# A change to a kernel

A Trainium2 kernel in Tile for eight cores. Each change is traced through the code before it is run; then its result is given, and at the end why.

## The inputs

From the reference program:

~~~python
D_MODEL = 2048
BATCH = 1
SEQ = 256
DEPTH = 1
A_HEAD_DIM = 128
A_WIDTH = D_MODEL // 2
A_HEADS = A_WIDTH // A_HEAD_DIM
A_CHUNK = 64
B_HEAD_DIM = 128
B_WIDTH = D_MODEL // 2
B_HEADS = B_WIDTH // B_HEAD_DIM
Q_BLOCK = 128
D_FF = -(-(8 * D_MODEL) // (3 * 256)) * 256
N_IN = 4 * A_WIDTH + 3 * B_WIDTH + B_HEADS + 2 * D_MODEL
RMS_EPS = 1e-6
CHUNK = 64
N_META = 16
D_RWKV = 1024
RWKV_HEAD = 64
N_RWKV_HEADS = D_RWKV // RWKV_HEAD
D_DECAY_LORA = 64
D_AAA_LORA = 64
D_CONV = 1024
CONV_GROUP = 64
CONV_WIDTH = 3
LNX_EPS = 64e-5
RW_COLS = 4 * D_RWKV + D_DECAY_LORA + D_AAA_LORA
CV_COLS = 4 * D_CONV
IN_COLS = RW_COLS + CV_COLS
D_MIX = D_RWKV + D_CONV
_drawn_inputs = setup_float32
def setup_float32(seed=0):
    out = dict(first_inputs(seed))
    for name, value in second_inputs(seed + 1).items():
        if name != "x":
            out[name + "_2"] = value
    return out
def setup_float32(seed=0):
    import zlib
    import numpy as np
    out = dict(_drawn_inputs(seed))
    spreads = {}
    factors = {'hgrn_norm_w': 4.455,
     'norm_mix_post': 2.983,
     'norm_ffn_pre': 3.057,
     'norm_ffn_post': 13.102,
     'w_lora_up_2': 5.448,
     'a0_2': 7.629,
     'k_k_2': 200.0,
     'k_a_2': 5.451,
     'lnx_g_2': 19.465,
     'lnx_b_2': 200.0,
     'b_fox_f': 5.033}
    for name, (base, spread) in spreads.items():
        noise = np.random.default_rng([zlib.crc32(name.encode()), seed]).standard_normal(out[name].shape)
        drawn = base * np.exp(spread * noise) if base else spread * noise
        out[name] = __import__('jax').numpy.asarray(drawn.astype(out[name].dtype))
    for name, factor in factors.items():
        out[name] = (out[name] * factor).astype(out[name].dtype)
    return out
def setup_inputs():
    return {k: jnp.asarray(v).astype(jnp.bfloat16) for k, v in setup_float32(0).items()}
~~~

## The kernel

This version passes the check below. Parts that the changes do not touch are left out, as marked.

~~~python
import numpy as np
import ml_dtypes
import concourse.bass as bass
from concourse import mybir
bf = mybir.dt.bfloat16
f32 = mybir.dt.float32
AF = mybir.ActivationFunctionType
OP = mybir.AluOpType
AX = mybir.AxisListType
G = [list(range(8))]
EPS = 1e-6
LNX_EPS = 64e-5
DEC = float(np.exp(-0.5))
def input_shard_spec():
    A = ("core_a", "core_b", "hbm")
    return {
        "w_up_a": (None, None, A),
        "w_up_b": (None, None, A),
        "w_o": (None, None, A),
        "w_ffn_down": (None, None, A),
        "w_out_2": (None, None, A),
        "b_fox_f": (None, A),
# ... lines 23 to 59 left out
def kernel(tc, ins, outs):
    nc = tc.nc
    V, S, T, PL, SY = nc.vector, nc.scalar, nc.tensor, nc.gpsimd, nc.sync
# ... lines 63 to 65 left out
    def act(out, in_, func, **kw):
        return S.activation(out, in_, func, **kw)
    def hold(dma, trig):
        tc.add_manual_dep(dma.ins, trig.ins.name, mybir.DependencyInfo(mybir.DependencyClass.Sync, mybir.DependencyReason.DATA), reason="load")
    def group(*dsts, stream=None):
        kw = {} if stream is None else dict(stream=stream)
        return tc.collective(replica_groups=G, shared_outs=list(dsts), sems=len(dsts), **kw)
    def send(cc, i, dst, src, to="S p R f"):
        n = cc.remote_dma_broadcast_einops(dst, src, remote_sem=cc.sems[i], repeat="R p f -> " + to)
        cc.wait_inc(cc.sems[i], n, acquire=[dst])
        return cc.last_trigger
    turn = [0]
    def exchange(dst, src):
        turn[0] ^= 1
        with group(dst, stream="ab"[turn[0]]) as cc:
            return send(cc, 0, dst, src)
    with tc.sbuf_pool(name="sb", bufs=1) as SB, tc.psum_pool(name="pp", bufs=1) as PP:
        R0, R1, R2 = 0, 45120, 45120 + 24576
        RT = R2 + 45056
        RM = RT + 4 * 8192 + 8704
        KO = RM + 28672
        cur = {}
        def at(name, shape, dt, off):
            return SB.tile(shape, dt, name=name, offset=off)
        def bump(region, name, shape, dt):
            sz = int(np.prod(shape[1:])) * (2 if dt == bf or dt == mybir.dt.int16 else 4)
            sz = (sz + 31) // 32 * 32
            base, lim = {"RM": (RM, KO), "KO": (KO, 212832), "B2": (R1, RT), "HG": (R2 + 32768, RT), "T1": (RM + 12288, KO), "B3": (RM, KO), "FB": (RT + 24576, RT + 32768)}[region]
            o = cur.get(region, base)
            assert o + sz <= lim, (name, region, o + sz - lim)
            cur[region] = o + sz
            return SB.tile(shape, dt, name=name, offset=o)
        ring = {"ps": (0, 1, 2, 3, 4), "pj": (5, 6, 7)}
        nxt = {}
        def bank(tag):
            if tag[0] == "b":
                return tag
            nxt[tag] = (nxt.get(tag, -1) + 1) % len(ring[tag])
            return "b%d" % ring[tag][nxt[tag]]
        def ps(name="ps", tag="ps"):
            return PP.tile([128, 512], f32, name=name, tag=bank(tag), bufs=1)
        def psb(name="psb", tag="ps"):
            return PP.tile([128, 1024], bf, name=name, tag=bank(tag), bufs=1)
# ... lines 109 to 119 left out
        cb = bump("KO", "cb", [128, 896], bf)
# ... lines 121 to 123 left out
        S.dma_start(out=ca[:], in_=c1_d[:])
        S.dma_start(out=cd[:], in_=c3_d[:])
# ... lines 126 to 131 left out
        def vec(name, src, n):
            nonlocal nrow
            (S if nrow < 51 else PL).dma_start(out=(prow1 if nrow < 51 else prow)[nrow : nrow + n, :], in_=src)
            rows[name] = nrow
            nrow += n
# ... lines 137 to 144 left out
        SY.dma_start_transpose(out=xT[:, 0:8, :], in_=ins["x"][0, :, 0:1024])
        SY.dma_start_transpose(out=xT[:, 8:16, :], in_=ins["x"][0, :, 1024:2048])
# ... lines 147 to 166 left out
        A_ORD = (1, 0, 2, 3)
        def load_a(j):
            SY.dma_start(out=wa[:, :, j, :], in_=kp(win[:, bass.ds(pid * 128 + A_ORD[j] * 1024, 128)]))
        def load_b(j):
            SY.dma_start(out=wb[:, :, j * 128 : j * 128 + 128], in_=kp(win[:, bass.ds(pid * 128 + 4096 + j * 1024, 128)]))
        load_a(0)
        SY.dma_start_transpose(out=xo[:], in_=ins["x"][0, :, bass.ds(pid * 256, 256)])
        SY.dma_start_transpose(out=mT[:], in_=ins["meta_tokens_2"][:, :])
# ... lines 175 to 182 left out
        SY.dma_start(out=wg[:, :, 0:256], in_=kp(win[:, bass.ds(pid * 256 + 7176, 256)]))
        SY.dma_start(out=wg[:, :, 256:512], in_=kp(win[:, bass.ds(pid * 256 + 9224, 256)]))
        SY.dma_start(out=wub[:], in_=kp(ins["w_up_b"][0]))
        SY.dma_start(out=wua[:], in_=kp(ins["w_up_a"][0]))
        SY.dma_start(out=w2l[:], in_=kp(ins["w_in_2"][0][:, 4096:4224]))
        wfi = ins["w_ffn_in"][0]
        def load_wf(c, trig, q):
            half, nk, width, off = q % 2, (8, 4)[c], (256, 448)[c], (0, 256)[c]
            k0 = q // 2 * nk
            src = wfi[k0 * 128 : (k0 + nk) * 128, bass.ds(pid * 704 + half * 5632 + off, width)]
            hold(SY.dma_start(out=wfc[c][:, k0 : k0 + nk, half * width : half * width + width], in_=kp(src)), trig)
        ra = bump("KO", "ra", [128, 5 * 128], bf)
        ke, be, ve = (bump("KO", n, [128, 320], bf) for n in ("ke", "be", "ve"))
# ... lines 196 to 205 left out
        def col(name, i=0):
            return (pv1 if rows[name] < 51 else pv)[:, rows[name] + i : rows[name] + i + 1]
        def rsq(out, in_, scale, eps, bias=0.0):
            t = bump_tmp(in_)
            act(t, in_, AF.Ln, scale=scale, bias=eps_ap(eps))
            act(out, t, AF.Exp, scale=-0.5, bias=bias if bias == 0.0 else eps_ap(bias))
        epst = {}
        def eps_ap(v):
            if v not in epst:
                t = bump("KO", "eps%d" % len(epst), [128, 1], f32)
                V.memset(t[:], v)
                epst[v] = t
            return epst[v][:]
        lnt = [bump("KO", "lnt%d" % i, [128, 272], f32) for i in range(2)]
        lni = [0]
        def bump_tmp(in_):
            lni[0] ^= 1
            return lnt[lni[0]][0 : in_.shape[0], 0 : in_.shape[-1]]
# ... lines 224 to 236 left out
        r0 = bump("KO", "r0", [128, 256], f32)
        rsq(r0[:], pS[:, 0:256], 1.0 / 2048, EPS)
        lb = bump("KO", "lb", [128, 3], f32)
        V.tensor_tensor(lb[:, 2:3], col("lb", 1), col("lb", 0), OP.subtract)
        act(lb[:, 2:3], lb[:, 2:3], AF.Exp)
        V.tensor_scalar(lb[:, 2:3], lb[:, 2:3], 1.0, None, OP.add)
        V.reciprocal(lb[:, 0:1], lb[:, 2:3])
        V.tensor_scalar(lb[:, 1:2], lb[:, 0:1], -1.0, 1.0, OP.mult, OP.add)
        def m(name, w=256, dt=f32, n=128):
            return bump("RM", name, [n, w], dt)
        def hg(name, w=256, dt=f32):
            return bump("HG", name, [128, w], dt)
        def proj(w_of, out, N=256, rhs=h):
            for kt in range(16):
                T.matmul(out, w_of(kt), rhs[:, kt, 0:N], start=kt == 0, stop=kt == 15)
        def sigm(out, z, w, L):
            act(L, z, AF.Exp, scale=-1.0)
            act(L, L, AF.Ln, bias=1.0)
            act(out, L, AF.Exp, scale=-1.0)
        pz = ps(tag="pj")
        proj(lambda kt: wa[:, kt, 0, :], pz[:, 0:256])
# ... lines 258 to 265 left out
        V.tensor_scalar(z[:], z[:], -40.0, None, OP.max)
        act(e_[:], z[:], AF.Exp, scale=-1.0)
        act(L[:], e_[:], AF.Ln, bias=1.0)
        act(e_[:], e_[:], AF.Ln, scale=lb[:, 0:1], bias=1.0)
        kk_, b = m("kh"), m("b")
        V.tensor_tensor(e_[:], e_[:], L[:], OP.subtract)
        V.tensor_tensor_scan(b[:], onesf[:], e_[:], 0.0, OP.mult, OP.add)
        V.tensor_tensor(z[:], z[:], L[:], OP.add)
        act(kk_[:], z[:], AF.Exp, scale=-1.0)
        oml = lb[:, 1:2]
        for kt in range(16):
# ... lines 277 to 285 left out
        for t in range(2):
            act(vf[:, t * 128 : t * 128 + 128], pvv[:, t * 256 : t * 256 + 128], AF.Copy, scale=r0c[:, t : t + 1])
            V.scalar_tensor_tensor(ls[:, t : t + 1], pvv[:, t * 256 + 128 : t * 256 + 129], r0c[:, t : t + 1], bfox[:], OP.mult, OP.add)
        lx = m("lx", 4)
        V.tensor_scalar(lx[:, 0:2], ls[:], 0.0, None, OP.min)
        V.scalar_tensor_tensor(lx[:, 2:4], lx[:, 0:2], 2.0, ls[:], OP.mult, OP.subtract)
        act(lx[:, 2:4], lx[:, 2:4], AF.Exp)
        act(lx[:, 2:4], lx[:, 2:4], AF.Ln, bias=1.0)
        V.tensor_tensor(ls[:], lx[:, 0:2], lx[:, 2:4], OP.subtract)
        U = m("U", 256)
        PL.memset(U[:], 1.0)
# ... lines 297 to 308 left out
        Kt, Qt = [], []
        for li, B in enumerate((128, 64, 32, 16)):
            n = 128 // B
            d = hg("d%d" % li)
            b3, d3 = blk(b[:], 2 * B), blk(d[:], 2 * B)
            V.tensor_tensor(d3, b3, b3[:, :, B - 1 : B].broadcast_to([128, n, 2 * B]), OP.subtract)
            act(d3[:, :, 0:B], d3[:, :, 0:B], AF.Exp, scale=-1.0)
            act(d3[:, :, B : 2 * B], d3[:, :, B : 2 * B], AF.Exp)
            kt_, qt_ = hg("kt%d" % li, 256, bf), hg("qt%d" % li, 256, bf)
            k3, q3 = blk(kt_[:], 2 * B), blk(qt_[:], 2 * B)
# ... lines 319 to 346 left out
        P = m("P", 384, bf)
        S.copy(P[:], pl[:, 0:384])
        d = hg("dd")
        d3, b3 = blk(d[:], 16), blk(b[:], 16)
        V.tensor_tensor(d3, b3, b3[:, :, 7:8].broadcast_to([128, 16, 16]), OP.subtract)
        V.tensor_scalar(d[:], d[:], 85.0, -85.0, OP.min, OP.max)
        eq, ek = hg("eq"), hg("ek")
        act(eq[:], d[:], AF.Exp)
        act(ek[:], d[:], AF.Exp, scale=-1.0)
        qd, kd = m("qd", 256, bf), m("kd", 256, bf)
        V.tensor_tensor(qd[:], eq[:], qh[:], OP.mult)
# ... lines 358 to 370 left out
        for t in range(2):
            act(vh[:, t * 128 : t * 128 + 128], pi_[:, t * 128 : t * 128 + 128], AF.Copy, scale=r0c[:, t : t + 1])
        po = ps()
        v0, v1 = vh[:, 0:128], vh[:, 128:256]
# ... lines 375 to 381 left out
        for t in range(2):
            sl_ = slice(t * 256, t * 256 + 256)
            V.tensor_tensor(sc[:, sl_], cm[:, sl_], pc[:, 0:256], OP.subtract)
            T.matmul(psc[:, sl_], qk[:, t * 128 : t * 128 + 128], qk[:, 256:512], start=True, stop=True)
            V.scalar_tensor_tensor(sc[:, sl_], psc[:, sl_], 128.0 ** -0.5, sc[:, sl_], OP.mult, OP.add)
            V.tensor_reduce(mx[:, t : t + 1], sc[:, sl_], AX.X, OP.max, negate=True)
            act(pe[:, sl_], sc[:, sl_], AF.Exp, bias=mx[:, t : t + 1], accum_out=mx[:, 2 + t : 3 + t])
            V.reciprocal(mx[:, 4 + t : 5 + t], mx[:, 2 + t : 3 + t])
            V.tensor_scalar(pe[:, sl_], pe[:, sl_], mx[:, 4 + t : 5 + t], None, OP.mult)
        ptp = psb()
        pairs = [(0, 0), (1, 0), (1, 1)]
        for i, (t, s) in enumerate(pairs):
            T.transpose(ptp[:, i * 128 : i * 128 + 128], pe[:, t * 256 + s * 128 : t * 256 + s * 128 + 128], ident)
        pT = m("pT", 384, bf)
# ... lines 396 to 400 left out
        ob = m("ob", 256, bf)
        S.copy(ob[:], pf[:, 0:256])
        eb = at("eb", [128, 2048], bf, RT + 24576)
        ea = at("ea", [128, 2048], bf, RT + 24576 + 4096)
        e8 = lambda t: t[:].rearrange("p (r f) -> p r f", r=8)
        trb = exchange(e8(eb), ob[:])
# ... lines 407 to 413 left out
        osq = m("osq", 256, bf)
        act(osq[:], po[:, 0:256], AF.Square)
        pr = ps()
        T.matmul(pr[:, 0:256], ones, osq[:], start=True, stop=True)
        rs = gz
        rsq(rs[:], pr[:, 0:256], 1.0 / 128, EPS)
        V.tensor_tensor(rs[:], rs[:], sl[:], OP.mult)
        oa = m("oa", 256, bf)
        V.tensor_tensor(oa[:], po[:, 0:256], rs[:], OP.mult)
        trg = exchange(e8(ea), oa[:])
        em = at("em", [128, 2, 8, 256], bf, RT)
        gx_ = group(em[:, 0], em[:, 1], stream="b")
        gcc = gx_.__enter__()
        hold(SY.dma_start(out=wo[:], in_=kp(ins["w_o"][0])), trb)
        for q in (0, 2):
            load_wf(0, trg, q)
# ... lines 430 to 437 left out
        rm = bump("RM", "rm", [128, 16], f32)
        rsq(rm[:], pm[:, 0:16], 1.0 / 2048, EPS)
        mh = bump("KO", "mh", [128, 16, 16], bf)
        V.tensor_tensor(mh[:], mT[:], rm[:].unsqueeze(1).broadcast_to([128, 16, 16]), OP.mult)
# ... lines 442 to 459 left out
        for j in range(2):
            js = slice(j * 256, j * 256 + 256)
            for r in range(8):
                T.matmul(pua[j][:, 0:256], wua[:, r, j * 128 : j * 128 + 128], e8(ea)[:, r, :], start=r == 0, stop=r == 7)
            V.tensor_tensor(sgt[0][:, js], sgt[0][:, js], pua[j][:, 0:256], OP.mult)
            V.tensor_tensor(mg[:, js], sgt[0][:, js], sgt[1][:, js], OP.add)
            trg = send(gcc, j, em[:, j], mg[:, js])
            if j == 0:
                load_wf(0, trg, 1)
# ... lines 469 to 474 left out
        def first_px(i):
            for kt in range(16):
                T.matmul(pxp[:, i * 256 : i * 256 + 256], wfc[0][:, kt, i * 256 : i * 256 + 128], xw2[:, kt, :], start=kt == 0, stop=kt == 15)
            S.copy(px0[:, i * 256 : i * 256 + 256], pxp[:, i * 256 : i * 256 + 256])
        first_px(0)
        def tail(pz, xo_, wpost, wnext_o, e_dst, rtag, TB, KB, before, mid):
# ... lines 481 to 484 left out
            if True:
                cc = tcc if rtag == "2" else cc1
                for j in range(2):
                    js = slice(j * 256, j * 256 + 256)
                    act(zs[:, js], pz[j][:, 0:256], AF.Copy, scale=wnext_o(j))
                    trz = send(cc, j, e_dst[:, j], zs[:, js])
                    if rtag == "1" and j == 1:
                        load_wf(1, trz, 1)
                    act(st[:, 0, js], pz[j][:, 0:256], AF.Square)
                    V.scalar_tensor_tensor(st[:, 1, js], pz[j][:, 0:256], col(wpost, j), xo_[:, js], OP.mult, OP.mult)
                    if j == 0:
                        V.tensor_scalar(zw[:, js], pz[j][:, 0:256], col(wpost, j), None, OP.mult)
                        V.tensor_tensor(st[:, 2, js], zw[:, js], zw[:, js], OP.mult)
                    else:
                        act(st[:, 2, js], pz[j][:, 0:256], AF.Square, scale=col(wpost, j))
                before()
                row = bump(TB, "row" + rtag, [1, 768], bf)
                prs = [ps(), ps(), ps()]
                for i in range(3):
                    for j in range(2):
                        T.matmul(prs[i][0:1, 0:256], ones[:, 0:1], st[:, i, j * 256 : j * 256 + 256], start=j == 0, stop=j == 1)
                S.copy(row[:, 0:256], prs[0][0:1, 0:256])
                V.tensor_copy(row[:, 256:512], prs[1][0:1, 0:256])
                S.copy(row[:, 512:768], prs[2][0:1, 0:256])
                trg = send(cc, 2, rows8[:], row[:], "S (R p) f")
                (tgx if rtag == "2" else cx1).__exit__(None, None, None)
            V.tensor_scalar(zw[:, 256:512], pz[1][:, 0:256], col(wpost, 1), None, OP.mult)
            mid(0)
# ... lines 513 to 516 left out
            r16_ = bump(KB, "rb" + rtag, [128, 256], bf)
            rsq(r16_[:], pa[:, 0:256], 1.0 / 2048, EPS)
            mid(1)
            return r16_, zw, trg, pb2
        def tail_rr(r16_, pb2, Sprev, rtag, KB):
            r = bump(KB, "r" + rtag, [128, 256], f32)
            S.copy(r[:], r16_[:])
            Sn = bump(KB, "S" + rtag, [128, 256], f32)
            V.tensor_tensor(Sn[:], r[:], pb2[:, 256:512], OP.mult)
            V.scalar_tensor_tensor(Sn[:], pb2[:, 0:256], 2.0, Sn[:], OP.mult, OP.add)
            V.tensor_tensor(Sn[:], Sn[:], r[:], OP.mult)
            V.tensor_tensor(Sn[:], Sn[:], Sprev[:], OP.add)
            rr = bump(KB, "rr" + rtag, [128, 256], f32)
            rsq(rr[:], Sn[:], 1.0 / 2048, EPS)
            return r, rr, Sn
        wn1 = bump("KO", "wn1", [128, 10], f32)
# ... lines 533 to 544 left out
        def ffn0(j, i):
            for r in range(8):
                T.matmul(pj0[:, i * 256 : i * 256 + 256], wfc[0][:, 2 * r + j, i * 256 : i * 256 + 128], ezw[:, j, r, :], start=i + j + r == 0, stop=j == 1 and r == 7, skip_group_check=True)
        def ffn0_part(part):
            for j, i in (((0, 0),), ((0, 1), (1, 0), (1, 1)))[part]:
                ffn0(j, i)
        rows8s = {"1": bump("T1", "rows81", [8, 768], bf)}
        cx1 = group(ezw[:, 0], ezw[:, 1], rows8s["1"][:], stream="c")
        cc1 = cx1.__enter__()
        r1b, zw1, trg, pst1 = tail(pzz, xof, "wmp", lambda j: wn1[:, j : j + 1], ezw, "1", "T1", "KO", lambda: first_px(1), ffn0_part)
        for q in (2, 4, 6, 3, 5, 7):
            load_wf(1, trg, q)
        trows = trg
        h2 = at("h2", [128, 16, 256], bf, RT + 32768)
        h2v = h2[:].rearrange("p (r j) t -> p j r t", j=2)
        xw2v = xw2[:].rearrange("p (r j) t -> p j r t", j=2)
        def bc(ap, n):
            return ap.unsqueeze(1).broadcast_to([128, n, 256])
        for e, j, q in ((PL, 1, 1), (V, 0, 0), (V, 0, 1), (V, 1, 0)):
            k = slice(4 * q, 4 * q + 4)
            e.tensor_tensor(h2v[:, j, k, :], ezw[:, j, k, :], bc(r1b[:], 4), OP.mult)
            e.tensor_tensor(h2v[:, j, k, :], h2v[:, j, k, :], xw2v[:, j, k, :], OP.add)
        r1, rr1, S1 = tail_rr(r1b, pst1, Sx, "1", "KO")
        x1o = bump("KO", "x1o", [128, 512], f32)
        for j in range(2):
            js = slice(j * 256, j * 256 + 256)
            V.tensor_tensor(x1o[:, js], zw1[:, js], r1[:], OP.mult)
        V.tensor_tensor(x1o[:], x1o[:], xof, OP.add)
# ... lines 573 to 575 left out
        def load_wd(rs, trig):
            for r in rs:
                hold(SY.dma_start(out=wd[:, r, :, :], in_=wdn[r * 704 : r * 704 + 640, :].rearrange("(j p) c -> p j c", p=128)), trig)
        w2i = at("w2i", [128, 16, 1152], bf, R0)
        wq = ins["w_in_2"][0]
        order = [4096, 1024, 0, 2048, 3072, 4224, 5248, 6272, 7296]
        wo2 = at("wo2", [128, 16, 256], bf, R0 + 36864)
        def load2(i, trig):
            src = wq[:, bass.ds(pid * 128 + order[i], 128)]
            hold(SY.dma_start(out=w2i[:, :, i * 128 : i * 128 + 128], in_=kp(src)), trig)
        ktord = [2 * r + j for j in range(2) for r in range(8)]
        def ffn_mm(out, w_of, rhs):
            for n, kt in enumerate(ktord):
                T.matmul(out, w_of(kt), rhs(kt), start=n == 0, stop=n == 15)
        load_wd(range(8), trows)
        hold(SY.dma_start(out=wd5[:], in_=wdn.rearrange("(r q) c -> q r c", q=704)[640:704]), trows)
        hold(SY.dma_start(out=wl[0:64, :], in_=ins["w_lora_up_2"][0]), trows)
        hold(SY.dma_start(out=wl[64:128, :], in_=ins["a_lora_up_2"][0]), trows)
        cur["RM"] = RM
        eact = [bump("RM", "eact%d" % j, [128 if j < 5 else 64, 8, 256], bf) for j in range(6)]
        gbuf = [bump("FB", "gb%d" % i, [128, 256], f32) for i in range(2)]
        ubuf = [bump("FB", "ub%d" % i, [128, 256], f32) for i in range(2)]
# ... lines 598 to 601 left out
        for j in range(6):
            pj = ps(tag="pj") if j else pj0
            n = 128 if j < 5 else 64
            g_, u_, a_ = gbuf[j % 2], ubuf[j % 2], abuf[j]
            c, o_ = (0, j * 128) if j < 2 else (1, j * 128 - 256)
            wc, n_ = wfc[c], (256, 448)[c]
            rhs = lambda kt: h2[:, kt, :]
            if j == 0:
                pass
            elif j < 5:
                ffn_mm(pj[:, 0:256], lambda kt: wc[:, kt, o_ : o_ + 128], rhs)
                ffn_mm(pj[:, 256:512], lambda kt: wc[:, kt, n_ + o_ : n_ + o_ + 128], rhs)
                pg_, pu_ = pj[:, 0:256], pj[:, 256:512]
            else:
                ffn_mm(pj[:, 0:256], lambda kt: wf5[:, kt, :], rhs)
                pg_, pu_ = pj[0:64, 0:256], pj[64:128, 0:256]
            if j == 0:
                for i in range(2):
                    sl_ = slice(i * 256, i * 256 + 256)
                    V.tensor_tensor(u_[:], pj[:, sl_], r1b[:], OP.mult)
                    V.tensor_tensor(px0[:, sl_], px0[:, sl_], u_[:], OP.add)
# ... lines 623 to 625 left out
            if j < 5:
                V.tensor_tensor(u_[0:n], pu_, rr1[0:n], OP.mult)
            else:
                S.copy(u_[0:64], pu_)
                V.tensor_tensor(u_[0:64], u_[0:64], rr1[0:64], OP.mult)
            V.tensor_tensor(a_[0:n], g_[0:n], u_[0:n], OP.mult)
            if j == 2:
                zg = bump("FB", "zg", [128, 512], bf)
                x1g = at("x1g", [128, 8, 2, 256], bf, RT)
                for i in range(2):
                    js = slice(i * 256, i * 256 + 256)
                    zi = V.tensor_scalar(zg[:, js], x1o[:, js], col("gino", i), None, OP.mult)
                    if i == 0:
                        tc.keep_in_program_order(zi)
                x1f = x1g[:].rearrange("p r j t -> p r (j t)")
                with group(x1f, stream="c") as cc:
                    send(cc, 0, x1f, zg[:])
            trg = exchange(eact[j][:], a_[0:n])
            if j == 5:
                load2(1, trg)
                ef = at("ef", [128, 2, 8, 256], bf, RT + 8192)
                rows8s["2"] = at("rows82", [8, 768], bf, R0 + 36864)
                tgx = group(ef[:, 0], ef[:, 1], rows8s["2"][:], stream="c")
                tcc = tgx.__enter__()
        tc.keep_in_program_order(S.preload_act_table_set("natural_log_exp_and_others"))
        pfd = [ps(), ps()]
        for j in range(6):
            for jo in range(2):
                for r in range(8):
                    w_ = wd[:, r, j, jo * 128 : jo * 128 + 128] if j < 5 else wd5[:, r, jo * 128 : jo * 128 + 128]
                    T.matmul(pfd[jo][:, 0:256], w_, eact[j][:, r, :], start=j + r == 0, stop=j == 5 and r == 7)
        def w(name, width=320, dt=f32, n=128):
            sz = width * (2 if dt == bf else 4) + 32
            return bump("B2" if cur.get("B2", R1) + sz <= RT else "B3", name, [n, width], dt)
        pxs, pz2 = [w("pxs%d" % i, 272) for i in range(2)], []
        pxp2 = [None, None]
        wc2 = lambda i, kt: w2i[:, kt, i * 128 : i * 128 + 128] if i else w2l[:, kt, :]
        def second_px(i, part):
            if part == 0:
                pxp2[i] = ps(tag="pj")
            p = pxp2[i]
            for kt in range(8 * part, 8 * part + 8):
                T.matmul(p[:, 16:272], wc2(i, kt), x1g[:, kt // 2, kt % 2, :], start=kt == 0, stop=False, skip_group_check=True)
            for kt in range(8 * part, 8 * part + 8):
                T.matmul(p[:, 0:16], wc2(i, kt), mh[:, kt, :], start=False, stop=kt == 15, skip_group_check=True)
            if part:
                S.copy(pxs[i][:], p[:, 0:272])
        def second_z(i, j):
            if j == 0:
                pz2.append(ps(tag="pj"))
            for r in range(8):
                T.matmul(pz2[i][:, 0:256], wc2(i, 2 * r + j), ef[:, j, r, :], start=j + r == 0, stop=j == 1 and r == 7)
        r2b, zw2, trg, pst2 = tail(pfd, x1o[:], "wfp", lambda j: wn1[:, 4 + j : 5 + j], ef, "2", "B2", "B2", lambda: second_px(0, 0), lambda j: second_px(0, 1) if j == 0 else (second_z(0, 0), second_z(0, 1)))
        for i in (2, 3):
            load2(i, trg)
        hold(SY.dma_start(out=cb[:], in_=c2_d[:]), trg)
        for i in (4, 6, 7, 8, 5):
            load2(i, trg)
        gf = w("gf", 256, bf)
        hold(SY.dma_start(out=gf[:], in_=ins["norm_f_g_2"][None, :].broadcast_to([128, 256])), trg)
        hold(SY.dma_start(out=wo2[:], in_=kp(ins["w_out_2"][0])), trg)
        second_px(1, 0)
        second_px(1, 1)
# ... lines 689 to 694 left out
        om = w("om", 5)
        for i, nm in enumerate(("mul", "muk", "mur", "muv", "mug")):
            V.tensor_scalar(om[:, i : i + 1], col(nm), -1.0, 1.0, OP.mult, OP.add)
        oka = w("oka", 1)
        V.tensor_scalar(oka[:], col("k_a"), -1.0, 1.0, OP.mult, OP.add)
        sw, sa = w("sw"), w("sa", 272)
        kx, rx, vx = w("kx"), w("rx"), w("vx")
        kkr, bb = w("kkr"), w("bb")
        for t in (sw, kx, rx, vx, kkr, bb):
            PL.memset(t[:, 0:48], 0.0)
        D = slice(48, 320)
        RL = slice(64, 320)
# ... lines 707 to 710 left out
        PL.memset(Ws3[:, :, 0:1], 1.0)
        h3 = at("h3", [128, 16, 272], bf, RT + 32768)
        h3v = h3[:].rearrange("p (r j) t -> p j r t", j=2)
        x1gv = x1g[:].rearrange("p r j t -> p j r t")
        def h3_mul(e, j, q):
            k = slice(4 * q, 4 * q + 4)
            return e.tensor_tensor(h3v[:, j, k, 16:272], ef[:, j, k, :], bc(r2b[:], 4), OP.mult)
        def h3_add(e, j, q):
            k = slice(4 * q, 4 * q + 4)
            return e.tensor_tensor(h3v[:, j, k, 16:272], h3v[:, j, k, 16:272], x1gv[:, j, k, :], OP.add)
        def h3_part(e, j, q):
            m_ = h3_mul(e, j, q)
            if e is PL:
                tc.keep_in_program_order(m_)
            h3_add(e, j, q)
# ... lines 726 to 734 left out
        V.tensor_tensor(S2[:], S2[:], S1[:], OP.add)
        rsq(R3[:, 16:272], S2[:], 1.0 / 2048, EPS)
        tz = [w("tz%d" % i, 256) for i in range(2)]
        def shift(nm, i, raw, out):
            V.tensor_scalar(out, raw[:, 1:273], om[:, i : i + 1], None, OP.mult)
            V.scalar_tensor_tensor(out, raw[:, 0:272], col("mu" + nm), out, OP.mult, OP.add)
        def both(i):
            V.tensor_tensor(tz[i][:], pz2[i][:, 0:256], r2b[:], OP.mult)
            V.tensor_tensor(pxs[i][:, 16:272], pxs[i][:, 16:272], tz[i][:], OP.add)
# ... lines 744 to 749 left out
        h3_mul(V, 0, 0)
        act(lo[0:64], lo[0:64], AF.Exp, scale=-2.0)
        act(lo[0:64], lo[0:64], AF.Ln, bias=1.0)
        act(lo[0:64], lo[0:64], AF.Exp, scale=-1.0)
        ring["ps"], ring["pj"] = (0, 2, 3, 4), (5, 6, 1)
        prv = [(ps(tag="pj"), 2), (ps(tag="pj"), 3)]
        qk_ = lambda j, q: ktord[8 * j + 4 * q : 8 * j + 4 * q + 4]
        def rv_mm(kts, which=(0, 1)):
            for p, i in [prv[x] for x in which]:
                for kt in kts:
                    T.matmul(p[:, 0:272], w2i[:, kt, i * 128 : i * 128 + 128], h3[:, kt, :], start=kt == 1, stop=kt == ktord[7])
# ... lines 761 to 769 left out
        V.tensor_tensor(pxs[1][:, 16:272], pxs[1][:, 16:272], tz[1][:], OP.add)
        V.tensor_tensor(raws["k"][:, 1:273], pxs[1][:], R3[:], OP.mult)
        act(sw[:, D], sw[:, D], AF.Exp, scale=-1.0)
        ksq = w("ksq", 272, bf)
        V.tensor_scalar(kx[:, D], raws["k"][:, 1:273], om[:, 1:2], None, OP.mult)
        V.tensor_scalar(sa[:], pwa[1][:, 0:272], col("a0"), -40.0, OP.add, OP.max)
        V.scalar_tensor_tensor(kx[:, D], raws["k"][:, 0:272], col("muk"), kx[:, D], OP.mult, OP.add)
        act(sw[:, D], sw[:, D], AF.Ln, bias=1.0)
        act(sw[:, D], sw[:, D], AF.Exp, scale=-1.0)
        act(ksq[:], kx[:, D], AF.Square, scale=col("k_k"))
        for i in range(6):
            T.matmul(pwa[0][:, 0:256], ones, ef[:, 0, i, :], start=True, stop=True)
        rv_mm(qk_(1, 1))
        pn = ps()
        T.matmul(pn[:, 0:272], bones, ksq[:], start=True, stop=True)
        rn, Wi, cw_ = w("rn", 272), w("Wi"), w("cw_")
        V.tensor_tensor_scan(cw_[:], rmask[:].rearrange("p c t -> p (c t)"), sw[:], 0.0, OP.mult, OP.add)
        act(sa[:], sa[:], AF.Exp, scale=-1.0)
        act(sa[:], sa[:], AF.Ln, bias=1.0)
        act(Wi[:], cw_[:], AF.Exp, scale=DEC)
        V.tensor_scalar(rn[:], pn[:, 0:272], 1e-24, None, OP.max)
        h3_add(V, 0, 0)
        h3_add(V, 0, 1)
        rsq(rn[:], rn[:], float(2.0**20), 0.0, bias=float(10 * np.log(2.0)))
        act(sa[:], sa[:], AF.Exp, scale=-1.0)
        act(Ws3[:, :, 1:65], cw_[:].rearrange("p (c t) -> p c t", c=5), AF.Exp, scale=-DEC)
        V.scalar_tensor_tensor(kkr[:, D], kx[:, D], col("k_k"), rn[:], OP.mult, OP.mult)
        V.tensor_tensor(bb[:, D], kkr[:, D], sa[:], OP.mult)
        ra3 = ra[:].rearrange("p (c t) -> p c t", c=5)
        c5 = lambda t: t[:].rearrange("p (c t) -> p c t", c=5)
        hh_ = lambda hh: slice(64 * hh, 64 * hh + 64)
        be3, ke3, ve3 = c5(be), c5(ke), c5(ve)
        V.tensor_tensor(be3, c5(bb), c5(Wi), OP.mult)
        V.tensor_tensor(ra3[:, :, 64:128], c5(kkr), Ws3[:, :, 0:64], OP.mult)
        rk, rkb = w("rk", 256), w("rkb", 256, bf)
        sgx, lg = w("sgx", 256), w("lg", 256)
        u, cv, Cs = w("u", 274), w("cv", 256), w("Cs", 272)
        PL.memset(u[:, 0:2], 0.0)
        cv1 = w("cv1", 256)
        gc, sc_ = w("gc", 256), w("sc_", 256)
        mb = w("mb", 256, bf)
        emb = at("emb", [128, 8, 256], bf, RT)
        ema = at("ema", [128, 8, 256], bf, RT + 4096)
        pt_ = lambda out, in_, c: PL.tensor_scalar(out, in_, c, 0.0, OP.mult, OP.add)
        gx = w("gx", 272)
        got = {}
        def do_r():
            shift("r", 2, raws["r"], rx[:, D])
            V.tensor_tensor(ra3[:, :, 0:64], c5(rx), Ws3[:, :, 1:65], OP.mult)
            PL.tensor_tensor(rk[:], rx[:, RL], kx[:, RL], OP.mult)
            pt_(rkb[:], rk[:], col("r_k"))
        def do_v():
            shift("v", 3, raws["v"], vx[:, D])
        def do_ve():
            S.copy(ve[:], vx[:])
        def do_g0():
            V.tensor_tensor(raws["g"][:, 1:273], got["g"][:, 0:272], R3[:], OP.mult)
        def do_g1():
            shift("g", 4, raws["g"], gx[:])
            PL.tensor_scalar(sgx[:], gx[:, 16:272], -40.0, 0.0, OP.max, OP.add)
        def do_g2():
            sigm(sgx[:], sgx[:], 256, sgx[:])
            PL.tensor_tensor(sgx[:], gx[:, 16:272], sgx[:], OP.mult)
            pt_(lg[:], sgx[:], col("lnx_g"))
        def do_C():
            V.tensor_tensor(Cs[:], got["C"][:, 0:272], R3[:], OP.mult)
            PL.tensor_tensor(Cs[:], Cs[:], R3[:], OP.mult)
        def do_H0():
            V.tensor_tensor(u[:, 2:274], got["H"][:, 0:272], Cs[:], OP.mult)
            act(cv[:], u[:, 16:272], AF.Copy, scale=col("cw", 0))
        def do_H1():
            V.scalar_tensor_tensor(cv[:], u[:, 17:273], col("cw", 1), cv[:], OP.mult, OP.add)
            V.scalar_tensor_tensor(cv[:], u[:, 18:274], col("cw", 2), cv[:], OP.mult, OP.add)
        def do_gc0():
            V.tensor_tensor(gc[:], got["gc"][:, 16:272], R3[:, 16:272], OP.mult)
            V.tensor_scalar(sc_[:], gc[:], -40.0, None, OP.max)
        def do_gc1():
            sigm(sc_[:], sc_[:], 256, sc_[:])
            V.tensor_tensor(gc[:], gc[:], R3[:, 16:272], OP.mult)
            V.tensor_tensor(gc[:], gc[:], cv[:], OP.mult)
        def do_B():
            V.tensor_tensor(cv[:], gc[:], sc_[:], OP.mult)
            V.tensor_tensor(mb[:], got["B"][:, 16:272], cv[:], OP.mult)
            send(mc, 0, emb[:], mb[:])
        def fillers():
            for i, nm in ((4, "g"), (6, "C"), (7, "H"), (8, "gc"), (5, "B")):
                p = ps(tag="pj")
                for n, kt in enumerate(ktord[8:16] + ktord[0:8]):
                    lo_ = 0 if nm in "gCH" else 16
                    T.matmul(p[:, lo_:272], w2i[:, kt, i * 128 : i * 128 + 128], h3[:, kt, lo_:272], start=n == 0, stop=n == 15)
                    if n == 15:
                        got[nm] = p
                    yield
        fl = fillers()
        def fill(n):
            for _ in range(n):
                next(fl, None)
        mcc = group(emb[:], ema[:], stream="a")
        mc = mcc.__enter__()
        fill(8)
# ... lines 870 to 872 left out
        def mmx(o, l, r, st=True, sp=True):
            for hh in range(2):
                hs = hh_(hh)
                T.matmul(o[hs], l[hs], r[hs], start=st, stop=sp, skip_group_check=True)
# ... lines 877 to 879 left out
        tt3, qb3, L3 = c5(tt), c5(qb), c5(Lb)
        id64, idp = cb[:, 768:832], cb[:, 768:896]
        groups = ((0, 3), (3, 2))
        x2 = lambda ap, n: ap.unsqueeze(1).broadcast_to([128, n, ap.shape[-1]])
# ... lines 884 to 893 left out
        for c0, cn in groups:
            p, cs = npt[c0], slice(c0, c0 + cn)
            V.tensor_tensor(tt3[:, cs, :], pv3(p, cn, 128), x2(cb[:, 192:320], cn), OP.mult)
            S.copy(L3[:, cs, :], pv3(p, cn, 128)[:, :, 64:128])
            V.tensor_tensor(tt3[:, cs, :], tt3[:, cs, :], x2(idp, cn), OP.add)
        V.tensor_tensor(raws["v"][:, 1:273], prv[1][0][:, 0:272], R3[:], OP.mult)
# ... lines 900 to 906 left out
        for j in range(2):
            js = slice(j * 256, j * 256 + 256)
            tc.keep_in_program_order(PL.tensor_tensor(zw2[:, js], zw2[:, js], r2b[:], OP.mult))
            PL.tensor_tensor(x2o[:, js], x1o[:, js], zw2[:, js], OP.add)
# ... lines 911 to 914 left out
        def scores(c0, cn):
            p = ps()
            for c in range(c0, c0 + cn):
                o = (c - c0) * 192
                mmx(p[:, o : o + 128], ke3[:, c, :], ra3[:, c, :])
                mmx(p[:, o + 128 : o + 192], be3[:, c, :], ra3[:, c, 0:64])
            V.tensor_tensor(sk3[:, c0 : c0 + cn, :], pv3(p, cn, 192), x2(cb[:, 0:192], cn), OP.mult)
        def tokens(c0, cn):
            pt = psb()
            for c in range(c0, c0 + cn):
                for i, src in enumerate((ke3[:, c, :], be3[:, c, :], ve3[:, c, :], ra3[:, c, 64:128])):
                    o = (c - c0) * 256 + i * 64
                    for hh in range(2):
                        hs = hh_(hh)
                        T.transpose(pt[hs, o : o + 64], src[hs], ident[hs, hs])
            src = pt[:, 0 : cn * 256].rearrange("p (c t) -> p c t", c=cn)
            (S.copy if cn == 2 else V.tensor_copy)(tk3[:, c0 : c0 + cn, 0:256], src)
        def values(c0, cn):
            p = ps()
            for c in range(c0, c0 + cn):
                mmx(p[:, (c - c0) * 64 : (c - c0) * 64 + 64], sk3[:, c, 64:128], tk3[:, c, 128:192])
            S.copy(tk3[:, c0 : c0 + cn, 256:320], pv3(p, cn, 64))
        def bonus():
            pbn = ps()
            T.matmul(pbn[:, 0:256], bones, rkb[:], start=True, stop=True)
            V.tensor_tensor(rk[:], pbn[:, 0:256], vx[:, RL], OP.mult)
            PL.tensor_scalar(rk[:], rk[:], 1.0, col("lnx_b"), OP.mult, OP.add)
            PL.tensor_tensor(rk[:], rk[:], sgx[:], OP.mult)
        extra = [(scores, (1, 2)), (scores, (3, 2)), (scores, (0, 1)), (tokens, (0, 3)), (tokens, (3, 2)), (values, (0, 5))]
        def more():
            if extra:
                f, g = extra.pop(0)
                f(*g)
        for lv in range(5):
            gs = groups if lv < 3 else ((1, 2), (3, 2))
            for c0, cn in gs:
                p = ps()
                for c in range(c0, c0 + cn):
                    mmx(p[:, (c - c0) * 64 : (c - c0) * 64 + 64], L3[:, c, :], tt3[:, c, 0:64])
                V.tensor_tensor(qb3[:, c0 : c0 + cn, :], pv3(p, cn, 64), x2(cb[:, 320 + lv * 64 : 384 + lv * 64], cn), OP.mult)
            if lv == 0:
                for c0, cn in groups:
                    for c in range(c0, c0 + cn):
                        mmx(pT_[c0][:, (c - c0) * 128 : (c - c0) * 128 + 128], id64, tt3[:, c, :], c == c0, False)
            (do_r, do_v, do_g1, lambda: None, do_H1)[lv]()
            fill(4)
            for c0, cn in gs:
                b0 = min(c0, 3 * (c0 // 3))
                p = pT_[b0]
                for c in range(c0, c0 + cn):
                    o = (c - b0) * 128
                    mmx(p[:, o : o + 64], tt3[:, c, 64:128], qb3[:, c, :], False, False)
                    if lv < 4:
                        mmx(p[:, o + 64 : o + 128], qb3[:, c, :], tt3[:, c, 64:128], False, True)
                e = 128 if lv < 4 else 64
                src = p[:, (c0 - b0) * 128 : (c0 - b0 + cn) * 128].rearrange("p (c t) -> p c t", c=cn)
                S.copy(tt3[:, c0 : c0 + cn, 0:e], src[:, :, 0:e])
            if lv == 0:
                do_g0()
            if lv == 1:
                do_ve()
                do_C()
                more()
            if lv == 2:
                more()
                more()
            if lv == 3:
                do_g2()
                do_H0()
                more()
                bonus()
            if lv < 4:
                fill(4)
        while extra:
            more()
        fill(4)
        ring["ps"] = (0, 2, 3, 4, 7)
        gu = w("gu", 5 * 128, bf)
        gu3 = c5(gu)
        for c0, cn in ((0, 3), (3, 2)):
            p = ps()
            for c in range(c0, c0 + cn):
                o = (c - c0) * 128
                mmx(p[:, o : o + 128], tt3[:, c, 0:64], tk3[:, c, 192:320])
            if c0 == 3:
                V.tensor_scalar(gu[:, 384:640], p[:, 0:256], -1.0, None, OP.mult)
            else:
                act(gu[:, 0:384], p[:, 0:384], AF.Copy, scale=-1.0)
        fill(4)
        do_gc0()
        AT, Rn = w("AT", 192, bf), w("Rn", 256, bf)
        pAT, pRn = ps(), ps()
        Se = [w("Se%d" % i, 64, bf) for i in range(5)]
        def state0(c):
            p = pS4[:, c * 64 : c * 64 + 64]
            mmx(p, tk3[:, c, 0:64], tk3[:, c, 128:192], c == 0, False)
            mmx(p, tk3[:, c, 64:128], gu3[:, c, 64:128], False, c == 0)
        pS4 = ps()
        state0(0)
        V.tensor_scalar(Se[1][:], pS4[:, 0:64], Wsh[:, 64:65], None, OP.mult)
        for c in range(1, 4):
            mmx(pAT[:, (c - 1) * 64 : c * 64], gu3[:, c, 0:64], tk3[:, c, 64:128])
        S.copy(AT[:], pAT[:, 0:192])
        for c in range(1, 5):
            mmx(pRn[:, (c - 1) * 64 : c * 64], gu3[:, c, 0:64], sk3[:, c, 128:192])
        S.copy(Rn[:], pRn[:, 0:256])
        do_gc1()
        fill(3)
        py = ps()
        for c in range(1, 4):
            state0(c)
        for c in range(1, 5):
            o = py[:, (c - 1) * 64 : c * 64]
            mmx(o, tk3[:, c, 128:192], sk3[:, c, 0:64], c == 1, False)
            mmx(o, gu3[:, c, 64:128], sk3[:, c, 128:192], False, False)
        for c in range(1, 5):
            if c < 4:
                p = pS4[:, c * 64 : c * 64 + 64]
                mmx(p, id64, Se[c][:], False, False)
                mmx(p, AT[:, (c - 1) * 64 : c * 64], Se[c][:], False, True)
                V.tensor_scalar(Se[c + 1][:], p, Wsh[:, c * 65 + 64 : c * 65 + 65], None, OP.mult)
            o = py[:, (c - 1) * 64 : c * 64]
            mmx(o, Se[c][:], ra3[:, c, 0:64], False, False)
            mmx(o, Se[c][:], Rn[:, (c - 1) * 64 : c * 64], False, c == 4)
            if c < 4:
                fill(2)
        yb, ys = w("yb", 256, bf), w("ys", 256, bf)
        V.tensor_copy(yb[:], py[:, 0:256])
        fill(4)
        pcen, pvr = ps(), ps()
        T.matmul(pcen[:, 0:256], cb[:, 640:768], yb[:], start=True, stop=True)
        act(ys[:], pcen[:, 0:256], AF.Square)
        pwarm = ps()
        fill(96)
        for i in range(0):
            T.matmul(pwarm[:, 0:272], ones, h3[:, i, :], start=True, stop=True)
        T.matmul(pvr[:, 0:256], bones, ys[:], start=True, stop=True)
        for i in range(6):
            T.matmul(pwarm[:, 0:272], ones, h3[:, i, :], start=True, stop=True)
        mn, vr = w("mn", 256), w("vr", 256)
        do_B()
        V.tensor_tensor(mn[:], pcen[:, 0:256], lg[:], OP.mult)
        rsq(vr[:], pvr[:, 0:256], 1.0 / 64, LNX_EPS)
        V.tensor_tensor(mn[:], mn[:], vr[:], OP.mult)
        ma = w("ma", 256, bf)
        V.tensor_tensor(ma[:], mn[:], rk[:], OP.add)
        me.__exit__(None, None, None)
        trg = send(mc, 1, ema[:], ma[:])
        mcc.__exit__(None, None, None)
        ms.__exit__(None, None, None)
        ring["ps"] = (0, 1, 2, 3, 4, 5, 6, 7)
        of = at("of", [128, 2, 8, 256], bf, RT + 16384)
        po2 = [ps(), ps()]
        ssq, tot, junk = w("ssq", 2), w("tot", 2), w("junk", 256)
        tsl = lambda t: slice(t * 128, t * 128 + 128)
        for t in range(2):
            o = po2[t][:, 0:256]
            for j in range(2):
                T.matmul(o[:, j * 128 : j * 128 + 128], x2o[:, j * 256 + t * 128 : j * 256 + t * 128 + 128], ident, start=j == 0, stop=False, skip_group_check=True)
            for r in range(8):
                T.matmul(o, emb[:, r, tsl(t)], wo2[:, 8 + r, :], start=False, stop=False, skip_group_check=True)
        efs = [at("efin%d" % t, [128, 8, 258], bf, RT + 8192 if t == 0 else RT + 24576) for t in range(2)]
        fcc = group(efs[0][:], efs[1][:], stream="b")
        fc = fcc.__enter__()
        for t in range(2):
            o = po2[t][:, 0:256]
            for r in range(8):
                T.matmul(o, ema[:, r, tsl(t)], wo2[:, r, :], start=False, stop=r == 7, skip_group_check=True)
            act(junk[:], o, AF.Square, accum_out=ssq[:, t : t + 1])
            fin = w("fin%d" % t, 258, bf)
            V.tensor_tensor(fin[:, 0:256], o, gf[:], OP.mult)
            V.tensor_copy(fin[:, 256:257], ssq[:, t : t + 1])
            V.tensor_tensor(fin[:, 257:258], ssq[:, t : t + 1], fin[:, 256:257], OP.subtract)
            send(fc, t, efs[t][:], fin[:])
        fcc.__exit__(None, None, None)
        for t in range(2):
            V.tensor_reduce(tot[:, t : t + 1], efs[t][:, :, 256:258], AX.XY, OP.add)
            rsq(tot[:, t : t + 1], tot[:, t : t + 1], 1.0 / 2048, EPS)
            V.tensor_scalar(of[:, t], efs[t][:, :, 0:256], tot[:, t : t + 1], None, OP.mult)
            SY.dma_start(out=outs[0][0, t * 128 : t * 128 + 128, :], in_=of[:, t].rearrange("p r f -> p (r f)"))
~~~

## The check

Each version is built for the chip and then run in the instruction-level simulator with its race detector on. The run must end, and the outputs must be finite and agree with the reference within bounds. A version can fail by a data race, a semaphore race, a deadlock, NaN or inf, wrong values, a read of memory that it has not written, or a refusal by the build. The simulator fills memory that was never written with NaN and refuses most reads of bytes that still belong to an earlier tile. Tile gives a tile its slot at its first write; tiles of one tag take their slots in the order in which the code first writes them, while other ready work may be reordered; a deadlock over slots is found when the kernel is built.

## Change 1, to the kernel above

~~~diff
--- before.py
+++ after.py
@@ -812,6 +812,7 @@
         ema = at("ema", [128, 8, 256], bf, RT + 4096)
         pt_ = lambda out, in_, c: PL.tensor_scalar(out, in_, c, 0.0, OP.mult, OP.add)
         gx = w("gx", 272)
+        vb = w("vb", 320, bf)
         got = {}
         def do_r():
             shift("r", 2, raws["r"], rx[:, D])
@@ -821,7 +822,7 @@
         def do_v():
             shift("v", 3, raws["v"], vx[:, D])
         def do_ve():
-            S.copy(ve[:], vx[:])
+            S.copy(vb[:], vx[:])
         def do_g0():
             V.tensor_tensor(raws["g"][:, 1:273], got["g"][:, 0:272], R3[:], OP.mult)
         def do_g1():
@@ -957,6 +958,9 @@
                     for c in range(c0, c0 + cn):
                         mmx(pT_[c0][:, (c - c0) * 128 : (c - c0) * 128 + 128], id64, tt3[:, c, :], c == c0, False)
             (do_r, do_v, do_g1, lambda: None, do_H1)[lv]()
+            if lv == 2:
+                pve = ps()
+                T.matmul(pve[:, 0:320], cb[:, 640:768], vb[:], start=True, stop=True)
             fill(4)
             for c0, cn in gs:
                 b0 = min(c0, 3 * (c0 // 3))
@@ -976,6 +980,7 @@
                 do_C()
                 more()
             if lv == 2:
+                S.copy(ve[:], pve[:, 0:320])
                 more()
                 more()
             if lv == 3:
@@ -1038,12 +1043,10 @@
             mmx(o, Se[c][:], Rn[:, (c - 1) * 64 : c * 64], False, c == 4)
             if c < 4:
                 fill(2)
-        yb, ys = w("yb", 256, bf), w("ys", 256, bf)
-        V.tensor_copy(yb[:], py[:, 0:256])
+        ys = w("ys", 256, bf)
+        act(ys[:], py[:, 0:256], AF.Square)
         fill(4)
-        pcen, pvr = ps(), ps()
-        T.matmul(pcen[:, 0:256], cb[:, 640:768], yb[:], start=True, stop=True)
-        act(ys[:], pcen[:, 0:256], AF.Square)
+        pvr = ps()
         pwarm = ps()
         fill(96)
         for i in range(0):
@@ -1053,7 +1056,7 @@
             T.matmul(pwarm[:, 0:272], ones, h3[:, i, :], start=True, stop=True)
         mn, vr = w("mn", 256), w("vr", 256)
         do_B()
-        V.tensor_tensor(mn[:], pcen[:, 0:256], lg[:], OP.mult)
+        V.tensor_tensor(mn[:], py[:, 0:256], lg[:], OP.mult)
         rsq(vr[:], pvr[:, 0:256], 1.0 / 64, LNX_EPS)
         V.tensor_tensor(mn[:], mn[:], vr[:], OP.mult)
         ma = w("ma", 256, bf)
@@ -1074,21 +1077,24 @@
             for r in range(8):
                 T.matmul(o, emb[:, r, tsl(t)], wo2[:, 8 + r, :], start=False, stop=False, skip_group_check=True)
         efs = [at("efin%d" % t, [128, 8, 258], bf, RT + 8192 if t == 0 else RT + 24576) for t in range(2)]
-        fcc = group(efs[0][:], efs[1][:], stream="b")
+        hv = [slice(0, 64), slice(64, 128)]
+        fcc = group(*[efs[t][p] for t in range(2) for p in hv], stream="b")
         fc = fcc.__enter__()
         for t in range(2):
             o = po2[t][:, 0:256]
             for r in range(8):
                 T.matmul(o, ema[:, r, tsl(t)], wo2[:, r, :], start=False, stop=r == 7, skip_group_check=True)
-            act(junk[:], o, AF.Square, accum_out=ssq[:, t : t + 1])
             fin = w("fin%d" % t, 258, bf)
+            act(junk[:], o, AF.Square, accum_out=fin[:, 256:258].bitcast(f32))
             V.tensor_tensor(fin[:, 0:256], o, gf[:], OP.mult)
-            V.tensor_copy(fin[:, 256:257], ssq[:, t : t + 1])
-            V.tensor_tensor(fin[:, 257:258], ssq[:, t : t + 1], fin[:, 256:257], OP.subtract)
-            send(fc, t, efs[t][:], fin[:])
+            for i, p in enumerate(hv):
+                send(fc, 2 * t + i, efs[t][p], fin[p])
         fcc.__exit__(None, None, None)
         for t in range(2):
-            V.tensor_reduce(tot[:, t : t + 1], efs[t][:, :, 256:258], AX.XY, OP.add)
-            rsq(tot[:, t : t + 1], tot[:, t : t + 1], 1.0 / 2048, EPS)
-            V.tensor_scalar(of[:, t], efs[t][:, :, 0:256], tot[:, t : t + 1], None, OP.mult)
-            SY.dma_start(out=outs[0][0, t * 128 : t * 128 + 128, :], in_=of[:, t].rearrange("p r f -> p (r f)"))
+            for i, p in enumerate(hv):
+                c = tot[p, t : t + 1]
+                V.tensor_reduce(c, efs[t][p, :, 256:258].bitcast(f32), AX.XY, OP.add)
+                act(lnt[i][p, 0:1], c, AF.Ln, scale=1.0 / 2048, bias=eps_ap(EPS)[p])
+                act(c, lnt[i][p, 0:1], AF.Exp, scale=-0.5)
+                V.tensor_scalar(of[p, t], efs[t][p, :, 0:256], c, None, OP.mult)
+                SY.dma_start(out=outs[0][0, t * 128 + 64 * i : t * 128 + 64 * i + 64, :], in_=of[p, t].rearrange("p r f -> p (r f)"))
~~~

### Trace

1. The hunks in order.
 - Hunk 1: new SBUF tile `vb`, [128, 320] bf16, through `w` (region B2, or B3 when B2 is full).
 - Hunk 2: `do_ve` writes `vb` instead of `ve`.
 - Hunk 3: at `lv == 2`, `pve = ps()` and one matmul `cb[:, 640:768]` x `vb` into columns 0:320.
 - Hunk 4: at `lv == 2`, after the tt3 copies, `S.copy(ve[:], pve[:, 0:320])`.
 - Hunk 5: `yb`, `pcen` and its matmul go; `ys` becomes the square of `py`.
 - Hunk 6: `mn` reads `py` instead of `pcen`.
 - Hunk 7: the last group has four destinations and four semaphores (64-partition halves of `efs[t]`). The sum of squares travels as fp32 bits in `fin[:, 256:258]`. The last normalisation runs per half, with `lnt[i]` named directly.

2. Space. `vb` takes 640 bytes and `yb` gave back 512, a growth of 128 bytes per partition. `w` falls back from B2 to B3 (28672 bytes). Some `w` tiles are left out, so the total cannot be formed. Growth is small; nothing printed points at the assert.

3. Is `vb` whole when the matmul reads it? `vx[:, 0:48]` is set by `PL.memset(t[:, 0:48], 0.0)`, and `shift("v", 3, raws["v"], vx[:, D])` writes 48:320. `do_v` runs at lv 1, and `do_ve` later in lv 1 copies all 320 columns. The matmul comes at lv 2. `cb` comes from the `c2_d` load and is already read before the level loop, at `x2(cb[:, 192:320], cn)`. Both operands are bf16 in SBUF from partition 0; the output is 320 x 4 = 1280 bytes, inside a 2 KiB bank. Legal.

4. Who reads `ve`, and when? Only `tokens`, through `ve3`. The list `extra` is scores, scores, scores, tokens, tokens, values. Lv 1 pops scores(1,2). Lv 2 now copies `ve`, then pops scores(3,2) and scores(0,1). Lv 3 pops tokens(0,3), and tokens(3,2) and values come in `while extra`. The copy at lv 2 therefore precedes the first transpose of `ve3`. `ve` is written once, fully, under the same name. Closed by `S.copy(ve[:], pve[:, 0:320])` standing before the two `more()` calls.

5. Does `pve` sit on a bank that something else needs? The last printed ring for "ps" before the loop is (0, 2, 3, 4); lines 870 to 914 are partly left out and hold `pT_` and `npt`. Lv 2 takes two `ps()` for qb, then `pve`, then two for scores. Those after `pve` cannot reach its bank before one full turn, and if they did, they would wait for `S.copy(ve...)`, which stands earlier in the code. What `pve` waits for is an older qb or scores tile, whose reader is also earlier. Fillers use "pj" (5, 6, 1). A long-lived tile in a "ps" ring bank would already have met the many allocations per turn of this loop, so `pT_` is presumably in banks of its own; no printed line shows it. No cycle follows.
 The `start=True` clears written-bits only in `pve`'s own bank, which no other live tile shares. The Trainium skill, page PSUM, states that the clearing covers one 2 KiB bank in the quadrants written.

6. Is moving the mean subtraction sound? The values enter through `tk3[:, c, 128:192]` (the `ve` tokens), and through `values`, which fills `tk3[:, c, 256:320]` from them. `gu3[:, c, 64:128]` is built from that part. `state0`, `py` and the chain of `Se` carry the value channel as an output index: key-side factors multiply on the other index. Each term of `py` is linear in `ve` and leaves the value channel alone, so centring `ve` within each head centres `py`.
 The old `pcen` came from the same matrix slice on the same [channel, token] layout, and its squares fed `rsq(vr, ..., 1/64, LNX_EPS)`, so the slice is a per-head mean removal; its constants are left out. The bonus still uses `vx[:, RL]`, uncentred, as before. Zero columns stay zero. The bf16 rounding of the centred values leaves a mean error of rounding size, comparable to the old rounding of `yb`. No value fault.

7. Reads of `py`. After `mmx(..., False, c == 4)` finishes at c = 4, ScalarE squares `py`, and later VectorE reads it for `mn`. GpSimd never touches it. Ring of five after the loop: gu k and k+1, `pAT` k+2, `pRn` k+3, `pS4` k+4, `py` k, `pvr` k+1, `pwarm` k+2. `pwarm` now follows `pAT`, which was read by `S.copy(AT...)` long before. With the ring of eight, `po2` may wait for an older tile, but `mn` needs only `pvr`, `lg` and `py`, so no loop forms.

8. The accumulator output. `fin[:, 256:258].bitcast(f32)` starts 512 bytes into a tile padded to 32 bytes, so it is 4-byte aligned, one fp32 per partition. The accumulation is fp32, so no low-precision accumulation. The earlier `accum_out` into a never-cleared `mx` shows that it overwrites. VectorE writes 0:256 and ScalarE 256:258: disjoint, and `send` reads both after tracked writes. `ssq` is allocated but neither written nor read.

9. Do the fp32 bits cause trouble when carried as bf16? The low half of an fp32 can look like a bf16 NaN. The remote copy is bf16 to bf16, with no cast, and no arithmetic reads 256:258 as bf16: `tensor_scalar` reads 0:256, `tensor_reduce` reads the bitcast. A copy moves bytes. Whether the simulator inspects copied bytes for non-finite bf16 values is not shown; this is a remaining risk.

10. Four sends. `hv` gives partitions 0:64 and 64:128; `efs[t][p]` is [64, 8, 258] and `fin[p]` is [64, 258], which fits "S p R f". Indices 2t + i are 0, 1, 2, 3 against `sems=len(dsts)` = 4; each semaphore has one send and one `wait_inc`. Destinations are disjoint by partition. Earlier groups use three; whether four meets a limit of the builder is not shown. `rows8` at 8 partitions shows that 128 partitions are not required.

11. Last normalisation. The reduce input is [64, 8, 1] fp32, step 516 bytes, start 512: aligned. `AX.XY` sums eight cores. Partitions of `c`, `lnt[i][p, 0:1]`, `eps_ap(EPS)[p]` and `of[p, t]` all start at 0 or 64 together. `eps_ap(EPS)` was filled earlier. `lnt[i]` is written before it is read. Each half waits only for its own send, and reads only its own partitions. Output rows are t*128 + 64i to +64: 0, 64, 128, 192, covering all 256.

12. Weighing. No fault was found in order, coverage, alignment or arithmetic. The riskiest new access is the fp32 sum carried through a bf16 message; it closes at `efs[t][p, :, 256:258].bitcast(f32)`, the only reader. Next is the later write of `ve`, closed by its place before `tokens`. The forecast is a pass, with residual doubt about a finiteness test on the copied bits and the unseen bank lines.

Verdict before the run: it passes the check (chance of passing: 77 in 100).

### Result

The version produced NaN or inf.

~~~text
concourse.bass_interp.WorkerFailure: Worker process crashed during simulation: 1 (exit code 1), 2 (exit code 1), 3 (exit code 1), 4 (exit code 1), 5 (exit code 1), 6 (exit code 1), 8 (exit code 1)
Worker 1 raised bass_rust.NonfiniteError: fin0_2213 has 1 nan elements, 0.006056201550387597%
(The other workers' errors are in this exception's `raised`, and on stderr.)
~~~

## Trying a fix

Step 9 left this open. The message's 1 of 0.006056 % is 1 of 16512 = 64 x 258: one half of `fin0`. The bf16 send inspects elements, and a half of the fp32 sum reads as NaN. As fp32, each word's upper half is finite bf16 data or the sum's own.

~~~diff
--- before.py
+++ after.py
@@ -1077,5 +1077,5 @@
             for r in range(8):
                 T.matmul(o, emb[:, r, tsl(t)], wo2[:, 8 + r, :], start=False, stop=False, skip_group_check=True)
-        efs = [at("efin%d" % t, [128, 8, 258], bf, RT + 8192 if t == 0 else RT + 24576) for t in range(2)]
+        efs = [at("efin%d" % t, [128, 8, 129], f32, RT + 8192 if t == 0 else RT + 24576) for t in range(2)]
         hv = [slice(0, 64), slice(64, 128)]
         fcc = group(*[efs[t][p] for t in range(2) for p in hv], stream="b")
@@ -1085,7 +1085,7 @@
             for r in range(8):
                 T.matmul(o, ema[:, r, tsl(t)], wo2[:, r, :], start=False, stop=r == 7, skip_group_check=True)
-            fin = w("fin%d" % t, 258, bf)
-            act(junk[:], o, AF.Square, accum_out=fin[:, 256:258].bitcast(f32))
-            V.tensor_tensor(fin[:, 0:256], o, gf[:], OP.mult)
+            fin = w("fin%d" % t, 129)
+            act(junk[:], o, AF.Square, accum_out=fin[:, 128:129])
+            V.tensor_tensor(fin[:, 0:128].bitcast(bf), o, gf[:], OP.mult)
             for i, p in enumerate(hv):
                 send(fc, 2 * t + i, efs[t][p], fin[p])
@@ -1094,7 +1094,7 @@
             for i, p in enumerate(hv):
                 c = tot[p, t : t + 1]
-                V.tensor_reduce(c, efs[t][p, :, 256:258].bitcast(f32), AX.XY, OP.add)
+                V.tensor_reduce(c, efs[t][p, :, 128:129], AX.XY, OP.add)
                 act(lnt[i][p, 0:1], c, AF.Ln, scale=1.0 / 2048, bias=eps_ap(EPS)[p])
                 act(c, lnt[i][p, 0:1], AF.Exp, scale=-0.5)
-                V.tensor_scalar(of[p, t], efs[t][p, :, 0:256], c, None, OP.mult)
+                V.tensor_scalar(of[p, t], efs[t][p, :, 0:128].bitcast(bf), c, None, OP.mult)
                 SY.dma_start(out=outs[0][0, t * 128 + 64 * i : t * 128 + 64 * i + 64, :], in_=of[p, t].rearrange("p r f -> p (r f)"))
~~~

An fp32 word is non-finite only if its upper bf16 half has an all-ones exponent; the products are finite, and word 128 is the finite sum. Each row stays 516 bytes, so offsets, space and the four counts are unchanged. The new risk is `bitcast(bf)` on fp32 slices, once as an output and once with three dimensions. Values of the centred `ve` and the four-way group also remain unproven, since the run stopped before the output comparison. Chance of passing: 84 in 100.

The patched version passed the check.

The pass bears out sending fp32 words and shows the centred `ve`, four sends and fp32 views agree together; no hunk was tested alone. It only quiets the check: each row carries the same 516 bytes, and nothing of the change is given up. That the send did the inspecting is inferred, since the message names no instruction. Restoring the two-column split of `ssq` is another place to mend. The patched version was not run on a chip.

## Why change 1 failed

The rule that the message and the repair together support is that the simulator tests copied elements for finiteness in the dtype of the access, even where no arithmetic reads them as that dtype. Before the change, `V.tensor_copy` and `OP.subtract` split the sum into two finite bf16 numbers.

On a chip only the checker objects: the Trainium skill, page DMA, makes a cast a matter of differing dtypes, and here both sides are bf16, so the bytes would arrive intact (not run).

The trace in hindsight. Step 9 reached the place and let it go. It closed with "A copy moves bytes" and kept the finiteness test as "a remaining risk", without counting how often the pattern occurs. The low 16 bits of an fp32 sum are close to arbitrary; read as bf16, their exponent is all ones for about 1 pattern in 256. With 256 sums per core that gives about one expected per core, 8 over the eight cores, so 77 in 100 was too high unless copies are exempt.

Step 12 closed the access on the bitcast reader as "the only reader", though the sends touch the same columns first as bf16.

The patched version keeps the centred `ve`, the four sends and the reads of `py`, and it passes with them.

To carry over. When a change packs fp32 bits into a bf16 tile that is then sent as bf16, count how often a half-word decodes as NaN or inf, and check every access made in the narrow dtype, copies included. Carrying finite bf16 pairs in an fp32 tile does not have this problem.
